# A change to a kernel

A Trainium2 kernel in raw Bass. Each change is traced through the code before it is run; then its result is given, and at the end why.

## The inputs

From the reference program:

~~~python
D_MODEL = 1024
BATCH = 1
SEQ = 1024
DEPTH = 1
DEC_BATCH = 8
DEC_SEQ = 16
PAST_LEN = 256
CHUNK = 64
Q_BLOCK = 128
RET_HEADS = 8
RET_HD = 64
FOX_HEADS = 8
FOX_HD = 64
D_RET = RET_HEADS * RET_HD
D_FOX = FOX_HEADS * FOX_HD
D_MIX = D_RET + D_FOX
IN_COLS = 4 * D_RET + 3 * D_FOX + FOX_HEADS
SPLITS = [D_RET, 2 * D_RET, 3 * D_RET, 4 * D_RET, 4 * D_RET + D_FOX, 4 * D_RET + 2 * D_FOX, 4 * D_RET + 3 * D_FOX]
ROPE_BASE = 10000.0
N_KEYS = 128
N_EXPERTS = N_KEYS * N_KEYS
PEER_HEADS = 8
PEER_DKEY = 256
PEER_HALF = PEER_DKEY // 2
PEER_TOPK = 16
PEER_BLOCK = 128
EPS = 1e-6
kernel_name = 'retention_fox_peer_streaming_step'
F32 = jnp.float32
_drawn_inputs = setup_inputs
def setup_inputs(seed: int = 0) -> dict:
    key = jax.random.key(seed)
    ks = jax.random.split(key, 20)
    nrm = jax.random.normal
    return {
        'x_prompt': nrm(ks[0], (BATCH, SEQ, D_MODEL), F32),
        'x_sample': nrm(ks[1], (DEC_BATCH, DEC_SEQ, D_MODEL), F32),
        'cache_fox_k': nrm(ks[2], (DEPTH, DEC_BATCH, PAST_LEN, FOX_HEADS, FOX_HD), F32),
        'cache_fox_v': nrm(ks[3], (DEPTH, DEC_BATCH, PAST_LEN, FOX_HEADS, FOX_HD), F32),
        'cache_fox_logf': jax.nn.log_sigmoid(2.0 + nrm(ks[4], (DEPTH, DEC_BATCH, PAST_LEN, FOX_HEADS), F32)),
        'state_ret': 0.5 * nrm(ks[5], (DEPTH, DEC_BATCH, RET_HEADS, RET_HD, RET_HD), F32),
        'norm1_g': 1.0 + 0.02 * nrm(ks[6], (DEPTH, D_MODEL), F32),
        'w_in': nrm(ks[7], (DEPTH, D_MODEL, IN_COLS), F32) * (D_MODEL ** -0.5),
        'b_f': 2.0 + 0.5 * nrm(ks[8], (DEPTH, FOX_HEADS), F32),
        'fox_qn_g': 1.0 + 0.02 * nrm(ks[9], (DEPTH, FOX_HEADS, FOX_HD), F32),
        'fox_kn_g': 1.0 + 0.02 * nrm(ks[10], (DEPTH, FOX_HEADS, FOX_HD), F32),
        'ret_out_g': 1.0 + 0.02 * nrm(ks[11], (DEPTH, RET_HEADS, RET_HD), F32),
        'fox_out_g': 1.0 + 0.02 * nrm(ks[12], (DEPTH, FOX_HEADS, FOX_HD), F32),
        'w_out': nrm(ks[13], (DEPTH, D_MIX, D_MODEL), F32) * (D_MIX ** -0.5),
        'norm2_g': 1.0 + 0.02 * nrm(ks[14], (DEPTH, D_MODEL), F32),
        'peer_wq': nrm(ks[15], (DEPTH, D_MODEL, PEER_HEADS * PEER_DKEY), F32) * (D_MODEL ** -0.5),
        'peer_keys': nrm(ks[16], (DEPTH, 2, PEER_HEADS, N_KEYS, PEER_HALF), F32) * (PEER_HALF ** -0.5),
        'peer_u': nrm(ks[17], (DEPTH, N_EXPERTS, D_MODEL), F32) * (D_MODEL ** -0.5),
        'peer_v': nrm(ks[18], (DEPTH, N_EXPERTS, D_MODEL), F32) * (PEER_HEADS ** -0.5),
    }
def setup_inputs(seed=0):
    import zlib
    import numpy as np
    out = dict(_drawn_inputs(seed))
    spreads = {}
    factors = {'fox_qn_g': 3.387,
     'fox_kn_g': 2.723,
     'ret_out_g': 12.222,
     'fox_out_g': 7.645,
     'norm2_g': 7.889}
    for name, (base, spread) in spreads.items():
        noise = np.random.default_rng([zlib.crc32(name.encode()), seed]).standard_normal(out[name].shape)
        drawn = base * np.exp(spread * noise) if base else spread * noise
        out[name] = __import__('jax').numpy.asarray(drawn.astype(out[name].dtype))
    for name, factor in factors.items():
        out[name] = (out[name] * factor).astype(out[name].dtype)
    return out
~~~

## The kernel

This version passes the check below. Parts that the changes do not touch are left out, as marked.

~~~python
import math
import numpy as np
import concourse.bass as bass
from concourse import mybir
from contextlib import ExitStack
F32 = mybir.dt.float32
BF16 = mybir.dt.bfloat16
U32 = mybir.dt.uint32
I32 = mybir.dt.int32
ALU = mybir.AluOpType
ACT = mybir.ActivationFunctionType
AX = mybir.AxisListType
P = 128
D = 1024
KC = D // P
NP_TOK, NB, NS, PAST = 1024, 8, 16, 256
TILES = (NP_TOK + NB * NS) // P
PT = NP_TOK // P
ST = PT
NH, HD = 8, 64
GW = NH * HD
# ... lines 22 to 26 left out
def emit(nc, a):
    ctx = ExitStack()
    with ctx:
        def sb(name, shape, dt=F32):
# ... lines 31 to 33 left out
        M = flat("M", 51488)
# ... lines 35 to 45 left out
        ident = sb("ident", [P, P])
# ... lines 47 to 55 left out
        dec = sb("dec", [P, 2, 2, NH])
# ... lines 57 to 61 left out
        grow = spare[:, GW:GW + D]
# ... lines 63 to 67 left out
        small = sb("small", [P, 64])
# ... lines 69 to 82 left out
                def sem(name):
                    used.append(nc.alloc_semaphore(f"{name}_{len(phases)}"))
                    return used[-1]
# ... lines 86 to 90 left out
        def phase_norm(block, sem, ps):
# ... lines 92 to 98 left out
            xt = Rreg[:, quarter:quarter + TILES * D].rearrange("p (s d) -> p s d", s=TILES)
# ... lines 100 to 117 left out
            def _(sp):
# ... lines 119 to 121 left out
                for t in range(TILES):
                    sp.dma_start(xt[:, t, :], x_rows(t)).then_inc(x_in[t], 16)
                    if t == 0:
                        load_w(RQ, 1, wq_in)
                    if t == 1:
                        for dst, src in turns:
                            sp.dma_start(dst[tuple(slice(None) for _ in dst.shape)], src).then_inc(rot_in, 16)
                for dst, src in loads:
                    sp.dma_start(dst[tuple(slice(None) for _ in dst.shape)], src).then_inc(const_in, 16)
# ... lines 131 to 138 left out
            def _(act):
                act.dma_start(grow1, a["norm1_g"].partition_broadcast(P)
                              .rearrange("p a c -> p (a c)")).then_inc(first_in, 16)
                act.dma_start(ident[:, :], a["c_ident"]).then_inc(first_in, 16)
                def square(t):
# ... lines 144 to 146 left out
                    nc.scalar.activation(junk, xt[:, t, :], ACT.Square, accum_out=small[:, t:t + 1]).then_inc(sq_done, 1)
# ... lines 148 to 257 left out
        def projection(groups, tiles):
            def body(block, sem, ps):
# ... lines 260 to 272 left out
                if with_ff:
                    sq_done, ss_done, rs_done = sem("sq_done"), sem("ss_done"), sem("rs_done")
                    pool_step, out_done = sem("pool_step"), sem("out_done")
# ... lines 276 to 291 left out
                def _(sp):
# ... lines 293 to 304 left out
                    for n, (g, t) in enumerate(steps):
                        if with_ff and n == 6:
                            sp.wait_ge(c_done, 1)
                            sp.dma_start(a["csd"], csum0).then_inc(out_done, 16)
                            sp.wait_ge(ffT, 2)
                            sp.dma_start(a["lft"], lgfT[:, NP_TOK:]).then_inc(out_done, 16)
                            outs += 2
                        if g in (FQ, FK) and with_ff:
                            sp.wait_ge(ev_done, order[n] + 1)
                            src, dk = (qT, "qts") if g == FQ else (kT, "kts")
                            sp.dma_start(a[dk][:, :, t * P:(t + 1) * P], src[:, :, t * P:(t + 1) * P]
                                         ).then_inc(out_done, 16)
# ... lines 317 to 327 left out
                        sp.dma_start(dst, src).then_inc(out_done, 16)
                        outs += 1
                    if with_ff:
                        sp.wait_ge(ff_log, 1)
                        sp.dma_start(a["new_fox_logf_p"][0, 0].rearrange("(t p) h -> p t h", p=P),
                                     lgf[:, 0:PT, :]).then_inc(out_done, 16)
                        sp.dma_start(a["new_fox_logf_s"][0].rearrange("b n h -> (b n) h"),
                                     lgf[:, ST, :]).then_inc(out_done, 16)
                        outs += 2
                    if outs:
                        sp.wait_ge(out_done, 16 * outs)
# ... lines 339 to 341 left out
                def _(pe):
# ... lines 343 to 356 left out
                    for n, (g, t) in enumerate(steps):
# ... lines 358 to 379 left out
                        if with_ff and n == 5:
                            pe.wait_ge(ffT, 1)
                            nc.tensor.transpose(ffpt[:, 0, 0:P], lgf[:, ST, :], ident[:, :]).then_inc(ft_done, 1)
# ... lines 383 to 517 left out
        def phase_retention(block, sem, ps):
# ... lines 519 to 543 left out
            sn_done, sn_out, out_done, oTt, oTm = sem("sn_done"), sem("sn_out"), sem("out_done"), sem("oTt"), sem("oTm")
# ... lines 545 to 553 left out
            def _(sp):
# ... lines 555 to 561 left out
                for s, t in enumerate(ORDER):
                    sp.wait_ge(rg_done, s + 1)
                    sp.dma_start(a["rets"][t], mixo[:, t, 0:GW]).then_inc(out_done, 16)
                    if t in PIECE:
                        r = PIECE[t]
                        sp.wait_ge(sn_out, r + 1)
                        for par in range(2):
                            sp.dma_start(a["new_state_ret_s"][0, :, 2 * r + par].rearrange("b d e -> d b e"),
                                         sadd[64 * par:64 * par + 64, r]).then_inc(out_done, 16)
                        if r == PAIRS - 1:
                            sp.wait_ge(out_done, 16 * (s + 1 + 2 * PAIRS))
                            sp.dma_start(wbuf[:, 1], a["w_in"][0, :, FQ * GW:(FQ + 1) * GW]
                                         .rearrange("(k p) c -> p k c", p=P)).then_inc(fq_in, 16)
                    if t == PT - 1:
                        sp.wait_ge(st_done, PT)
                        for par in range(2):
                            sp.dma_start(a["new_state_ret_p"][0, 0].rearrange("(r q) d e -> q d r e", q=2)[par],
                                         st[64 * par:64 * par + 64]).then_inc(out_done, 16)
                sp.wait_ge(out_done, 16 * (TILES + 2 + 2 * PAIRS))
            @block.tensor
            def _(pe):
                def scores(t, half):
                    s = AT[t]
                    if s >= 1:
                        pe.wait_ge(mask_done, 2 * (s - 1) + half + 1)
# ... lines 587 to 653 left out
                def gate(t, k):
# ... lines 655 to 657 left out
                    if k == 0 and s == 0:
                        pe.wait_ge(wg_in, 16 * KC)
# ... lines 660 to 689 left out
                for c in range(3):
# ... lines 691 to 695 left out
                    for k in range(KC):
                        last = nc.tensor.matmul(ff_bank[c][0:NH, 0:w], ffw[:, k, :], hT[:, k, 512 * c:512 * c + w],
                                                start=(k == 0), stop=(k == KC - 1))
                    last.then_inc(ff_row, 1)
            @block.vector
            def _(dve):
# ... lines 702 to 706 left out
                def mask(t):
                    s = AT[t]
                    for half in range(2):
                        dve.wait_ge(sc_done, 2 * s + half + 1)
# ... lines 711 to 715 left out
                        nc.vector.tensor_tensor(sT[:, s % 2, half], sc[half][:, :, :],
# ... lines 717 to 727 left out
                def spread(r):
# ... lines 729 to 739 left out
                def gated(t):
# ... lines 741 to 744 left out
                    nc.vector.tensor_reduce(small[:, o:o + 8], heads(tmp[:, s % 2, :]), AX.X, ALU.add).then_inc(ss_done, 1)
# ... lines 746 to 753 left out
                    link(nc.vector.tensor_tensor(heads(mixo[:, t, 0:GW]), heads(tmp[:, 4, :]),
                                                 bc(small[:, 32 + o:40 + o].unsqueeze(2), [P, NH, HD]), ALU.mult))
                    dve.sem_inc(rg_done, 1)
                mask(0)
                for s, t in enumerate(ORDER):
# ... lines 759 to 764 left out
                    if s + 1 < TILES and ORDER[s + 1] in PIECE:
                        spread(PIECE[ORDER[s + 1]])
                    gated(t)
            @block.gpsimd
            def _(pool):
                for s in range(TILES):
                    o = 8 * (s % 2)
                    pool.wait_ge(ss_done, s + 1)
                    nc.gpsimd.tensor_scalar(small[:, 16 + o:24 + o], small[:, o:o + 8], 1.0 / HD, EPS,
                                            ALU.mult, ALU.add).then_inc(pool_step, 1)
                    pool.wait_ge(pool_step, s + 1)
                    nc.gpsimd.tensor_tensor(small[:, 32 + o:40 + o], small[:, 16 + o:24 + o], nhalf[:, :], ALU.pow
# ... lines 777 to 805 left out
                act.wait_ge(ff_cp, 3)
        NSEG = 2 * PH
# ... lines 808 to 813 stand in the diff
        FIRST = [FOX.index((g, 0, GT * g)) for g in range(GROUPS)] + [len(FOX)]
        WIDE = [sum(t >= 4 for _, _, t in FOX[:n]) for n in range(len(FOX) + 1)]
# ... lines 816 to 819 left out
        def front_steps():
            rest, choice, banks = [], [], {}
            def add(thread, name, **parts):
                thread.append((name, {e: (p[0], list(p[1:])) for e, p in parts.items()}))
# ... lines 824 to 884 left out
            def values(g, n):
                t, nt = FOX[n][2], len(tiles_of(g))
                add(rest, ("foxv", g, n),
                    pe=(0.1 + 0.33 * (t + 1), ("act", ("foxq" if t >= 4 else "foxp", g, n)),
                        *bank("D", "act", ("foxv", g, n))),
                    act=(0.4, ("pe", ("foxv", g, n))))
                done = n + 1 - FIRST[g]
                if done % (2 * nt) == 0:
                    r = done // (2 * nt) - 1
                    add(rest, ("fout", g, r), pe=(0.9, ("act", ("foxv", g, n)), *bank("C", "dve", ("fout", g, r))),
                        dve=(0.9, ("pe", ("fout", g, r))))
            for g in range(GROUPS):
# ... lines 897 to 939 left out
                def turn_back(i):
                    add(rest, ("hxt", g, i), pe=(2.6, ("dve", ("hxn", g, i)), *bank("AB", "act", ("hxt", g, i))),
                        act=(1.4, ("pe", ("hxt", g, i))),
                        sp=(32.0 if g and i == GT - 1 else 6.0, ("act", ("hxt", g, i))))
                for step in ("n0 t0 n1 m00 t1 n2 m01 m02 m03 a0 m10 t2 x0 m11 m12 b0 m13 a1 "
                             "m20 x1 m21 b1 m22 m23 a2 x2").split():
# ... lines 946 to 952 left out
                    elif kind == "m":
                        q = int(step[2])
                        c, half = divmod(q, 2)
                        held = bank("CD"[c], "dve", ("hadd", g, i)) if half == 0 else []
                        add(rest, ("hmm", g, i, q),
                            pe=(3.8, ("act", ("hturn", g, i)), ("sp", ("hload", g)), *held))
                    elif kind == "a":
                        add(rest, ("hadd", g, i), dve=(1.5, ("pe", ("hmm", g, i, 3))), act=(1.2, ("dve", ("hadd", g, i))),
                            sp=(60.0 if g else 20.0, ("dve", ("hadd", g, i)), ("pe", ("hmm", g, i, 3))))
                        add(rest, ("hpow2", g, i), pool=(1.2, ("act", ("hadd", g, i))))
                    elif kind == "x":
                        old = [("pe", ("hxt", g, i - 2))] if i >= 2 else []
# ... lines 965 to 974 left out
                def score_keys(i):
                    old = [("dve", ("rtop", g, i - 2, 4))] if i >= 2 else []
                    add(rest, ("rscore", g, i), pe=(1.4, ("act", ("rturn", g, i)), ("sp", ("hxt", g, GT - 1)),
                                                    *bank("D", "act", ("rscore", g, i))),
# ... lines 979 to 985 stand in the diff
                            add(rest, ("rload", g, i // GT), sp=(42.0, ("pe", ("rscore", g, i - 1))))
                        data = ("sp", ("hload" if g == 0 else "hadd" if b < 2 else "rload", g)
                                + (() if g == 0 else (GT - 1,) if b < 2 else (b - 1,)))
                        last = [("act", ("hxt", g, block_of(g, i)[1]))]
# ... lines 990 to 1022 left out
        def deal(threads):
# ... lines 1024 to 1028 left out
            due, done, did = {e: [[] for _ in range(count[e] + 1)] for e in engines}, {}, {e: 0 for e in engines}
            landed, dots, tanh, freed = [], [], [], []
            mbytes = {"load": 4.0, "loadq": 0.8, "pload": 3.6, "phts": 1.5, "hload": 5.7, "hadd": 0.5, "hxt": 0.5,
# ... lines 1032 to 1040 left out
            def step_start(e, th):
# ... lines 1042 to 1044 left out
                if any(d not in done for d in need):
                    return None
                return max([free[e]] + [done[d] + 0.1 for d in need])
            def work_ready(e):
# ... lines 1049 to 1051 left out
                if e == "pool":
                    moved = done.get(("act", ("rexp", i // P // GT, i // P % GT)))
                    if moved is None or i >= NR and (i - NR) // 4 >= len(freed):
                        return None
                    empty = 0.0 if i < 5 else done.get(("pe", ("rq", 0, 5 if i < 7 else 7, 1)))
                    if empty is None:
# ... lines 1058 to 1063 stand in the diff
                if e == "pe":
# ... lines 1065 to 1072 stand in the diff
            def hoped(e):
                if e not in ("act", "pe") or 4 * did[e] + 3 >= len(landed):
                    return math.inf
                return max(landed[4 * did[e] + 3] + 1.3, free["dve"]) + (0.5 if e == "act" else 1.2)
            while True:
# ... lines 1078 to 1097 left out
                if th is not None:
# ... lines 1099 to 1102 left out
                    done[(e, name)] = start + parts[e][0]
                    if e == "sp" and landed:
                        backlog += 2.4 * (mbytes[name[0]] + (4.7 if name[0] in ("hadd", "hxt") and name[2] == GT - 1 else 0.0))
# ... lines 1106 to 1127 left out
            assert all(at[e][th] == len(queue[e][th]) for e in engines for th in range(len(threads)))
            return due
# ... lines 1130 to 1136 stand in the diff
            W0 = 26112
            kTg = M[:, W0:W0 + 4096].rearrange("p (r n) -> p r n", r=PAIRS)
            vg = M[:, W0 + 4096:W0 + 8192].rearrange("p (t c) -> p t c", t=PT)
            ck = M[:, W0:W0 + 2048].rearrange("p (s j c) -> p s j c", s=2, j=2)
            cv = M[:, W0 + 2048:W0 + 4096].rearrange("p (s j c) -> p s j c", s=2, j=2)
            vnew = M[0:NS, W0 + 4096:W0 + 8192].rearrange("p (b c) -> p b c", b=NB)
            def wout(g):
                o = W0 if g else 8192
                return M[:, o:o + 8192].rearrange("p (k c) -> p k c", k=KC)
            def wq(g, b):
                o = 4096 * b if g == 0 and b < 2 else W0 + 4096 * (b % 2)
                return M[:, o:o + 4096].rearrange("p (k c) -> p k c", k=KC)
            fq = M[:, 34304:35840].rearrange("p (r n) -> p r n", r=PAIRS)
            mix = M[:, 35840:38912].rearrange("p (t c) -> p t c", t=GT)
            S0 = 38912
            S = M[:, S0:S0 + 10528]
# ... lines 1153 to 1161 left out
            ckT = M[:, 34304:35328].rearrange("p (r n) -> p r n", r=PAIRS)
            psT = M[:, 35328:35712].rearrange("p (j m) -> p j m", j=3)
# ... lines 1164 to 1166 left out
            hTl = [(M[:, 35840:38912], S[:, 0:3072])[i // 3][:, D * (i % 3):D * (i % 3 + 1)].rearrange("p (k n) -> p k n", k=KC)
                   for i in range(LATE)]
            p_out = [M[:, 34304 + GW * i:34304 + GW * (i + 1)] for i in range(2)]
            p_turn = [M[:, 35328:35840], S[:, 7944:8456]]
            p_work, p_gain = S[:, 8456:8968], [S[:, 8968 + GW * i:8968 + GW * (i + 1)] for i in range(2)]
            p_sq = [spare[:, GW + D:], S[:, 9992:10504]]
            pw = [M[:, W0 + 4096 * i:W0 + 4096 * (i + 1)].rearrange("p (k c) -> p k c", k=KC) for i in range(2)]
            mT = S[:, 0:2048].rearrange("p (s k n) -> p s k n", s=2, k=KC)
            xt = S[:, 2048:5120].rearrange("p (i d) -> p i d", i=GT)
            xn = S[:, 5120:7168].rearrange("p (s d) -> p s d", s=2)
            xT = S[:, 7456:10528].rearrange("p (i k n) -> p i k n", i=GT, k=KC)
# ... lines 1178 to 1194 left out
            oh0 = M[:, 8192:9216].rearrange("p (k j) -> p k j", j=TOPK)
            keys2 = S[:, 5904:6928].rearrange("p (s i n) -> p s i n", s=2, i=4)
            keys4 = [M[:, o:o + 1024].rearrange("p (s i n) -> p s i n", s=2, i=4) for o in (37888, 34304)]
            def keysT(g, b):
                return keys2[:, b % 2] if g else keys4[b // 2][:, b % 2]
            sq = spare[:, GW + D:]
# ... lines 1201 to 1212 left out
            EF = ps("ef", [P, 2, 512])
            yp = ps("yp", [P, D])
# ... lines 1215 to 1227 left out
            pnd, ptr, pte, pva = (sem(x) for x in ("pnd", "ptr", "pte", "pva"))
            pt_out, pk_out, pv_out = ([sem(x + "0"), sem(x + "1")] for x in ("pt_out", "pk_out", "pv_out"))
# ... lines 1230 to 1236 stand in the diff
            gate_done, moved, g_moved = sem("gate_done"), sem("moved"), sem("g_moved")
# ... lines 1238 to 1245 stand in the diff
                def load_decay(u):
                    g, h = u // NH, u % NH
# ... lines 1248 to 1259 left out
                def load_hT(part):
                    for i in range(GT * part, GT * part + GT):
                        sp.dma_start(hTl[i].rearrange("p k n -> p (k n)"), a["hts"][GT + i]).then_inc(ph_in[part], 16)
                def load_wout(g, chunks=range(KC)):
                    for k in chunks:
                        sp.dma_start(wout(g)[:, k, :], a["w_out"][0, k * P:(k + 1) * P, :]).then_inc(w_in[k], 16)
                def front(step):
                    kind, g, arg = step[0], step[1], step[2:]
                    if kind == "pload":
                        q = arg[0]
                        if q == 0:
                            sp.wait_ge(q_mm, 10)
# ... lines 1272 to 1278 stand in the diff
                                     .rearrange("(k p) c -> p k c", p=P)).then_inc(pw_in[q % 2], 16)
                        if q == 0:
# ... lines 1281 to 1322 left out
                    elif kind == "loadq":
                        t0 = GT * g
                        if g:
                            sp.wait_ge(gate_done, t0)
                            sp.dma_start(fq, a["qts"][:, :, t0 * P:(t0 + GT) * P]).then_inc(fq_in, 16)
                            sp.dma_start(mix[:, :, 0:GW], a["rets"][t0:t0 + GT].rearrange("t p c -> p t c")
# ... lines 1329 to 1363 left out
                    elif kind == "hload":
                        sp.wait_ge(ofin, 4 * g + 4)
                        for i in range(GT):
# ... lines 1367 to 1369 left out
                            sp.dma_start(xt[:, i, :], src).then_inc(x_in, 16)
# ... lines 1371 to 1375 left out
                    elif kind == "hadd":
                        t = GT * g + arg[0]
                        sp.wait_ge(x1_add, 2 * t + 2)
                        sp.dma_start(a["x1"][t], xt[:, arg[0], :]).then_inc(x1_out, 16)
# ... lines 1380 to 1384 left out
                            load_wq(g, 0)
                            load_wq(g, 1)
# ... lines 1387 to 1393 stand in the diff
                    elif kind == "rload":
                        b = arg[0] + 1
# ... lines 1396 to 1398 left out
                            sp.wait_ge(s_mm, 4 * GT * g + GT * (b - 1))
                            sp.dma_start(keysT(g, b), a["keys_t"][:, 4 * b:4 * b + 4, :]).then_inc(key_in[b], 16)
# ... lines 1401 to 1409 stand in the diff
                             .rearrange("p a c -> p (a c)")).then_inc(g2_in, 16)
                sp.dma_start(e32[:, :], a["c_e32"]).then_inc(e32_in, 16)
                for t in range(TILES):
# ... lines 1413 to 1433 stand in the diff
                sp.wait_ge(pk_out[0], 8 * LATE)
                sp.wait_ge(pk_out[1], 8 * LATE)
# ... lines 1436 to 1438 left out
            def _(pool):
                steps_done = [0]
                def rsqrt(src, dst, scale):
                    nc.gpsimd.tensor_scalar(dst, src, scale, EPS, ALU.mult, ALU.add).then_inc(pstep, 1)
                    steps_done[0] += 1
                    pool.wait_ge(pstep, steps_done[0])
                    return nc.gpsimd.tensor_tensor(dst, dst, nhalf[:, 0:dst.shape[1]], ALU.pow)
                def front(step):
# ... lines 1447 to 1461 left out
                    elif kind == "hpow":
                        i = step[2]
                        pool.wait_ge(hs_done, GT * g + i + 1)
                        rsqrt(small[:, 8 * i:8 * i + 8], small[:, 24 + 8 * i:32 + 8 * i], 1.0 / HD).then_inc(rs_done, 1)
# ... lines 1466 to 1472 stand in the diff
                        pool.wait_ge(moved, 16 * t + 4 * (s + 1))
                    if n >= NR and n % 4 == NR % 4:
# ... lines 1475 to 1486 left out
            def _(act):
# ... lines 1488 to 1519 left out
                def front(step):
# ... lines 1521 to 1549 left out
                    elif kind == "spread":
# ... lines 1551 to 1594 left out
                    elif kind == "hadd":
                        t = GT * g + arg[0]
                        act.wait_ge(x1_add, 2 * t + 2)
                        if t >= 1:
                            act.wait_ge(xsq, t)
                        nc.scalar.activation(xT[:, GT - 1].rearrange("p k n -> p (k n)"), xt[:, arg[0], :], ACT.Square,
                                             accum_out=small[:, 48 + arg[0]:49 + arg[0]]).then_inc(xsq, 1)
                    elif kind == "hxt":
                        t = GT * g + arg[0]
                        act.wait_ge(xt_mm, t + 1)
                        nc.scalar.copy(xT[:, arg[0], 0:4, :], four(half_ab[0]))
                        nc.scalar.copy(xT[:, arg[0], 4:8, :], four(half_ab[1])).then_inc(xT_ev, 1)
# ... lines 1607 to 1618 left out
                    elif kind == "rscore":
# ... lines 1620 to 1623 left out
                        if arg[0] == 0:
                            act.wait_ge(x1_out, 16 * GT * (g + 1))
# ... lines 1626 to 1638 left out
                def spread_x(t, j):
                    if t >= 1:
                        act.wait_ge(dot_done, t * P - 3 + j)
                    for half in range(2):
                        act.wait_ge(rep_mm, 8 * t + 2 * j + half + 1)
                        nc.scalar.copy(xrep[:, j, 512 * half:512 * half + 512], EF[:, half, :]).then_inc(xr_ev, 1)
# ... lines 1645 to 1660 left out
            def _(pe):
# ... lines 1662 to 1710 left out
                def front(step):
                    kind, g, arg = step[0], step[1], step[2:]
                    if kind == "pmm":
                        j, half = arg
# ... lines 1715 to 1746 left out
                    elif kind == "fout":
# ... lines 1748 to 1750 left out
                        for i in range(nt):
                            last = nc.tensor.transpose(four(C)[:, i, :], oTs[:, u % 2, i, :], ident[:, :])
                        last.then_inc(otr_mm, 1)
                    elif kind == "skeys":
                        b = arg[0]
                        if b < NB:
                            pe.wait_ge(ck_in[b % 2], 16 * (b // 2 + 1))
                            claim("AB", kt_ev, b + 1)
                            for r in range(PAIRS):
                                for j in range(2):
                                    last = nc.tensor.transpose(four(half_ab[r // 2])[:, 2 * (r % 2) + j, :],
                                                               ck[:, b % 2, j, r * P:(r + 1) * P], ident[:, :])
                            last.then_inc(kt_mm, 1)
                        if b >= 1:
                            pe.wait_ge(spn, b)
                            claim("D", so_ev, 2 * b)
                            for j in range(2):
                                nc.tensor.transpose(four(Dk)[:, j, :], pns[:, j * P:(j + 1) * P], ident[:, :])
                            nc.tensor.transpose(four(Dk)[0:NS, 2, :], pns[:, PAST:PAST + NS], ident[:, :]).then_inc(st_mm, 1)
# ... lines 1770 to 1799 left out
                    elif kind == "sback":
                        pe.wait_ge(so_ev, 2 * NB)
                        claim("A", fT_ev, 1)
                        for r in range(PAIRS):
                            last = nc.tensor.transpose(four(half_ab[0])[:, r, :], foT[:, r, :], ident[:, :])
                        last.then_inc(fT_mm, 1)
                    elif kind == "hturn":
# ... lines 1807 to 1809 left out
                        for k in range(KC):
                            last = nc.tensor.transpose(four(half_ab[k // 4])[:, k % 4, :],
                                                       mix[:, arg[0], k * P:(k + 1) * P], ident[:, :])
                        last.then_inc(t_mm, 1)
                    elif kind == "hmm":
                        t, (c, half) = GT * g + arg[0], divmod(arg[1], 2)
                        if arg[1] == 0:
                            pe.wait_ge(m_ev, t + 1)
                        if half == 0:
                            claim("CD"[c], x1_add, 2 * t + c + 1)
                        for k in range(4 * half, 4 * half + 4):
                            if arg[0] == 0 and c == 0:
                                pe.wait_ge(w_in[k], 16 * (g + 1))
                            last = nc.tensor.matmul((C, Dk)[c][:, :], mT[:, t % 2, k, :],
                                                    wout(g)[:, k, 512 * c:512 * c + 512],
                                                    start=(k == 0), stop=(k == KC - 1))
                        if half:
                            last.then_inc(y_mm, 1)
                    elif kind == "hxt":
                        t = GT * g + arg[0]
                        pe.wait_ge(xn_done, t + 1)
                        claim("AB", xT_ev, t + 1)
                        for k in range(KC):
                            last = nc.tensor.transpose(four(half_ab[k // 4])[:, k % 4, :],
                                                       xn[:, t % 2, k * P:(k + 1) * P], ident[:, :])
                        last.then_inc(xt_mm, 1)
                    elif kind == "rq":
                        i, half = 4 * GT * g + arg[0], arg[1]
                        b, tt = block_of(g, arg[0])
                        if half == 0:
                            pe.wait_ge(xT_ev, GT * g + tt + 1)
                            pe.wait_ge(wq_in[b], 16 * (g + 1))
                            claim("AB"[i % 2], q_cp, i + 1)
                        for k in range(4 * half, 4 * half + 4):
                            last = nc.tensor.matmul(half_ab[i % 2], xT[:, tt, k, :], wq(g, b)[:, k, :],
                                                    start=(k == 0), stop=(k == KC - 1))
                        if half:
                            last.then_inc(q_mm, 1)
                    elif kind == "rturn":
# ... lines 1849 to 1851 left out
                        for s in range(4):
                            last = nc.tensor.transpose(four(C)[:, s, :], qsb[:, i % 2, s * P:(s + 1) * P], ident[:, :])
                        last.then_inc(qt_mm, 1)
                    elif kind == "rscore":
# ... lines 1856 to 1859 left out
                        claim("D", sc_ev, i + 1)
# ... lines 1861 to 1863 left out
                        last.then_inc(s_mm, 1)
                def fox_bank(n):
# ... lines 1866 to 1893 stand in the diff
                        for step in due["pe"][32 * t + k]:
                            front(step)
# ... lines 1896 to 1902 left out
            def _(dve):
# ... lines 1904 to 1940 left out
                def choose(g, tt, h0, h1, oh):
# ... lines 1942 to 2000 left out
                    for half in range(2):
                        for q in range(TOPK * h0, TOPK * h1, 64):
                            o = oh
                            dl(nc.vector.tensor_tensor(o, bc(cif[:, half, q:q + 64].unsqueeze(2), [P, 64, TOPK]),
# ... lines 2005 to 2010 left out
                            dl(nc.vector.tensor_reduce(sel[:, half, q:q + 64], o, AX.X, ALU.add))
# ... lines 2012 to 2019 left out
                def front(step):
# ... lines 2021 to 2097 left out
                    elif kind == "hsum":
                        t = GT * g + arg[0]
                        dve.wait_ge(sq_done, t + 1)
                        nc.vector.tensor_reduce(small[:, 8 * arg[0]:8 * arg[0] + 8], heads(sq), AX.X, ALU.add
                                                ).then_inc(hs_done, 1)
                    elif kind == "hnorm":
# ... lines 2104 to 2107 left out
                        dl(nc.vector.tensor_tensor(heads(mix[:, i, GW:]), heads(mix[:, i, GW:]),
                                                   bc(small[:, 24 + 8 * i:32 + 8 * i].unsqueeze(2), [P, NH, HD]), ALU.mult))
                        nc.vector.tensor_tensor(mix[:, i, GW:], mix[:, i, GW:], gain_fox[:, :],
                                                ALU.mult).then_inc(mix_done, 1)
                    elif kind == "hadd":
                        t, i = GT * g + arg[0], arg[0]
                        dve.wait_ge(x_in, 16 * GT * (g + 1))
                        for c in range(2):
                            dve.wait_ge(y_mm, 2 * t + c + 1)
                            nc.vector.tensor_tensor(xt[:, i, 512 * c:512 * c + 512], (C, Dk)[c][:, :],
                                                    xt[:, i, 512 * c:512 * c + 512], ALU.add).then_inc(x1_add, 1)
                    elif kind == "hxn":
                        t, i = GT * g + arg[0], arg[0]
                        dve.wait_ge(xrs, t + 1)
                        if i == 0:
# ... lines 2123 to 2130 stand in the diff
                        i, p = arg
                        if g == 0 and i == 0:
# ... lines 2133 to 2138 left out
                    elif kind == "rgate":
# ... lines 2140 to 2142 left out
                        dl(nc.vector.reciprocal(small[:, 56:64], ssum))
                        if t >= 1:
                            dve.wait_ge(g_moved, 16 * t)
                        nc.vector.tensor_tensor(gate[:, :].rearrange("p (h n) -> p h n", h=PH), ef,
                                                bc(small[:, 56:64].unsqueeze(2), [P, PH, TOPK]), ALU.mult
                                                ).then_inc(gate_done, 1)
                def dot(t, s):
                    n = t * P + s
                    dve.wait_ge(uv_in[n % NR], 16 * (n // NR) + 16)
                    if s < 4:
                        dve.wait_ge(xr_ev, 8 * t + 2 * s + 2)
                    row = ring[n % NR][:, 0:D]
# ... lines 2155 to 2157 left out
                def weigh(t, k):
# ... lines 2159 to 2175 left out
                    nc.vector.scalar_tensor_tensor(out=strips[:, n % 2], in0=bc(g[:, 2, :].unsqueeze(2), [P, 4, 32]),
                                                   scalar=1.0, in1=exg[:, :, :], op0=ALU.add, op1=ALU.mult
# ... lines 2178 to 2185 stand in the diff
                            front(step)
                        if t == 0 and s == 0:
                            dve.wait_ge(e32_in, 16)
                        dot(t, s)
                        if s % 4 == 3:
# ... lines 2191 to 2196 stand in the diff
        program(phase_norm)
        program(projection([RK, RV], [TILES] * 3))
# ... lines 2199 to 2202 left out
def shape_constants():
# ... lines 2204 to 2214 left out
    dec = np.stack([np.exp(grown), np.exp(-grown) * HD ** -0.5])
# ... lines 2216 to 2231 left out
    return {
# ... lines 2233 to 2236 left out
        "c_dec": np.ascontiguousarray(dec.transpose(2, 0, 1, 3)).astype(f), "c_sdec": sdec.astype(f),
# ... lines 2238 to 2244 left out
_OUTS = [("y_prompt", (1, NP_TOK, D)), ("y_sample", (NB, NS, D)),
# ... lines 2246 to 2249 left out
def kernel(**inputs):
# ... lines 2251 to 2258 left out
    data["c_wff"] = np.ascontiguousarray(
        np.asarray(inputs["w_in"])[0, :, 7 * GW:].reshape(KC, P, NH).transpose(1, 0, 2))
# ... lines 2261 to 2263 left out
    for name, v in data.items():
        arrays[f"in_{name}"] = v
# ... lines 2266 to 2272 stand in the diff
    emit(nc, a)
    r = _run(nc, [arrays], core_ids=[0])
    return tuple(r.results[0][f"out_{name}"] for name, _ in _OUTS)
~~~

## The check

Each version is built for the chip and then run in the instruction-level simulator with its race detector on. The run must end, and the outputs must be finite and agree with the reference within bounds. A version can fail by a data race, a semaphore race, a deadlock, NaN or inf, wrong values, a read of memory that it has not written, or a refusal by the build. The simulator fills memory that was never written with NaN and refuses most reads of bytes that still belong to an earlier tile.

## Change 1, to the kernel above

~~~diff
--- before.py
+++ after.py
@@ -808,6 +808,7 @@
         GROUPS = 3
         GT = TILES // GROUPS
         NR = 9
+        ROW = P - 20
         def tiles_of(g):
             return [t for t in range(GT * g, GT * g + GT) if t < PT]
         FOX = [(g, h, t) for g in range(GROUPS) for h in range(NH) for t in tiles_of(g)]
@@ -979,7 +980,7 @@
                         act=(0.7, ("pe", ("rscore", g, i)), *old))
                 for i in range(n + 1):
                     if g == 0 and i == 5:
-                        add(rest, ("spread", g), pe=(5.0, ("sp", ("hxt", g, GT - 1))), act=(5.0, ("pe", ("spread", g))))
+                        add(rest, ("spread", g), dve=(1.3, ("sp", ("hxt", g, GT - 1))), pe=(5.0, ("dve", ("spread", g))), act=(5.0, ("pe", ("spread", g))))
                     if i < n:
                         b = block_of(g, i)[0]
                         if g and i % GT == 0 and 1 <= i // GT < 3:
@@ -1058,6 +1059,8 @@
                         return None
                     return max(moved, empty, freed[(i - NR) // 4] if i >= NR else 0.0)
                 if e == "dve":
+                    if i % P == ROW and i // P + 1 < TILES and ("sp", ("hadd", (i // P + 1) // GT, GT - 1)) not in done:
+                        return None
                     return None if i >= len(landed) or summing() else landed[i]
                 if e == "act":
                     return None if 4 * i + 3 >= len(dots) or spreading() else dots[4 * i + 3] + 0.5
@@ -1065,8 +1068,7 @@
                     return None if i >= len(tanh) else tanh[i] + 0.5
                 t, k = divmod(i, 3)
                 need = (P * t + 3, P * t + 3, P * t + 3)[k] if i else -1
-                stored = (("hxt", t // GT, GT - 1) if i == 0 else ("hxt", 0, 0), ("hadd", t // GT, GT - 1),
-                          ("hxt", min(t + 1, TILES - 1) // GT, GT - 1))[k]
+                stored = ("hadd", (min(t + 1, TILES - 1) if k == 2 else 0) // GT, GT - 1)
                 if need >= len(dots) or ("sp", stored) not in done:
                     return None
                 return max(done[("sp", stored)], dots[need] if need >= 0 else 0.0)
@@ -1130,7 +1132,7 @@
         def phase_tail(block, sem, ps):
             ring = [M[:, 2 * i * D:2 * (i + 1) * D] for i in (4, 5, 6, 7, 8, 0, 1, 2, 3)]
             xrep = M[:, 18432:22528].rearrange("p (j d) -> p j d", j=4)
-            xTn = M[:, 22528:23552].rearrange("p (k n) -> p k n", k=KC)
+            x1b = M[:, 22528:23552]
             xb = M[:, 23552:24576]
             idxH = M[:, 24576:25344].bitcast(I32).rearrange("p (t k j) -> p t k j", t=6, j=4)
             gateH = M[:, 25344:26112].rearrange("p (t k j) -> p t k j", t=6, j=4)
@@ -1230,7 +1232,7 @@
             w_in, g2_in = [sem(f"w_in{k}") for k in range(KC)], sem("g2_in")
             sq_done, hs_done, pstep, rs_done, mix_done = (sem(x) for x in ("sq_done", "hs_done", "pstep", "rs_done", "mix_done"))
             t_mm, m_ev, y_mm, x1_add, x1_out = (sem(x) for x in ("t_mm", "m_ev", "y_mm", "x1_add", "x1_out"))
-            xsq, xrs, xn_done, xt_mm, xT_ev, xT_out = (sem(x) for x in ("xsq", "xrs", "xn_done", "xt_mm", "xT_ev", "xT_out"))
+            xsq, xrs, xn_done, xt_mm, xT_ev = (sem(x) for x in ("xsq", "xrs", "xn_done", "xt_mm", "xT_ev"))
             wq_in, key_in = [sem(f"wq_in{b}") for b in range(4)], [sem(f"key_in{b}") for b in range(4)]
             q_mm, q_cp, qt_mm, qT_ev, s_mm, sc_ev = (sem(x) for x in ("q_mm", "q_cp", "qt_mm", "qT_ev", "s_mm", "sc_ev"))
             top_done, sel_done, csub, gexp = (sem(x) for x in ("top_done", "sel_done", "csub", "gexp"))
@@ -1238,8 +1240,9 @@
             uv_in = [sem(f"uv_in{i}") for i in range(NR)]
             dot_done, uv_free, strip_done = sem("dot_done"), sem("uv_free"), sem("strip_done")
             gel1, gel2, elink, e32_in = sem("gel1"), sem("gel2"), sem("elink"), sem("e32_in")
-            xTn_in, rep_mm, xr_ev = sem("xTn_in"), sem("rep_mm"), sem("xr_ev")
-            y_out, xb_in, out_done = sem("y_out"), sem("xb_in"), sem("out_done")
+            x1b_in, x1b_used, row_done = sem("x1b_in"), sem("x1b_used"), sem("row_done")
+            rep_mm, xr_ev, y_out, out_done = sem("rep_mm"), sem("xr_ev"), sem("y_out"), sem("out_done")
+            rst = dec.rearrange("p a b h -> p (a b h)")[:, 0:TILES]
             due = deal(front_steps())
             @block.sync
             def _(sp):
@@ -1272,7 +1275,7 @@
                             sp.wait_ge(s_mm, 8)
                         if q == 1:
                             sp.wait_ge(q_mm, 4 * GT)
-                            sp.wait_ge(xT_out, 16 * GT)
+                            sp.wait_ge(xT_ev, GT)
                         if q == 2:
                             sp.wait_ge(pz, LATE)
                         sp.dma_start(pw[q % 2], a["w_in"][0, :, (FQ + q) * GW:(FQ + q + 1) * GW]
@@ -1387,7 +1390,6 @@
                     elif kind == "hxt":
                         t = GT * g + arg[0]
                         sp.wait_ge(xT_ev, t + 1)
-                        sp.dma_start(a["xts"][t], xT[:, arg[0]].rearrange("p k n -> p (k n)")).then_inc(xT_out, 16)
                         if g and arg[0] == GT - 1:
                             for b in range(2):
                                 sp.dma_start(keysT(g, b), a["keys_t"][:, 4 * b:4 * b + 4, :]).then_inc(key_in[b], 16)
@@ -1401,9 +1403,11 @@
                 def load_cache(b, name, dst, sems):
                     sp.dma_start(dst[:, b % 2], a[name][0, b].rearrange("(j p) h d -> p j (h d)", p=P)
                                  ).then_inc(sems[b % 2], 16)
-                def load_xTn(t):
-                    sp.wait_ge(xT_out, 16 * GT * (t // GT + 1))
-                    sp.dma_start(xTn.rearrange("p k n -> p (k n)"), a["xts"][t]).then_inc(xTn_in, 16)
+                def load_x1(t):
+                    sp.wait_ge(x1_out, 16 * GT * (t // GT + 1))
+                    if t >= 1:
+                        sp.wait_ge(x1b_used, t)
+                    sp.dma_start(x1b, a["x1"][t]).then_inc(x1b_in, 16)
                 for step in due["sp"][0][:1]:
                     front(step)
                 sp.dma_start(grow[:, :], a["norm2_g"].partition_broadcast(P)
@@ -1413,21 +1417,16 @@
                     for step in due["sp"][3 * t][0 if t else 1:]:
                         front(step)
                     if t == 0:
-                        load_xTn(0)
+                        load_x1(0)
                     else:
                         sp.wait_ge(y_out, t)
                         sp.dma_start(a["y_prompt"][0, (t - 1) * P:t * P, :], xb).then_inc(out_done, 16)
                     for step in due["sp"][3 * t + 1]:
                         front(step)
-                    if t >= 1:
-                        sp.wait_ge(out_done, 16 * t)
-                    sp.wait_ge(x1_out, 16 * GT * (t // GT + 1))
-                    sp.dma_start(xb, a["x1"][t]).then_inc(xb_in, 16)
                     for step in due["sp"][3 * t + 2]:
                         front(step)
                     if t + 1 < TILES:
-                        sp.wait_ge(xr_ev, 8 * t + 8)
-                        load_xTn(t + 1)
+                        load_x1(t + 1)
                 sp.wait_ge(y_out, TILES)
                 sp.dma_start(a["y_sample"].rearrange("b t d -> (b t) d"), xb).then_inc(out_done, 16)
                 sp.wait_ge(out_done, 16 * TILES)
@@ -1466,7 +1465,7 @@
                     elif kind == "hpow2":
                         i = step[2]
                         pool.wait_ge(xsq, GT * g + i + 1)
-                        rsqrt(small[:, 48 + i:49 + i], small[:, 51 + i:52 + i], 1.0 / D).then_inc(xrs, 1)
+                        rsqrt(small[:, 48 + i:49 + i], rst[:, GT * g + i:GT * g + i + 1], 1.0 / D).then_inc(xrs, 1)
                 def gather(n):
                     t, s = n // P, n % P
                     if s < 4:
@@ -1866,28 +1865,33 @@
                     return AB[:, :] if FOX[n][2] >= 4 else half_ab[n % 2]
                 def replicate_x(t, j):
                     if j == 0:
-                        pe.wait_ge(xTn_in, 16 * (t + 1))
+                        pe.wait_ge(row_done, t + 1)
                     for half in range(2):
                         piece = 8 * t + 2 * j + half
                         if piece >= 2:
                             pe.wait_ge(xr_ev, piece - 1)
-                        for k in range(4):
-                            for b in range(4):
-                                last = nc.tensor.matmul(EF[32 * b:32 * b + 32, half, k * P:(k + 1) * P],
-                                                        xTn[:, 4 * half + k, 32 * j:32 * j + 32], ident[:, :],
-                                                        start=True, stop=True)
+                        for b in range(4):
+                            last = nc.tensor.matmul(EF[32 * b:32 * b + 32, half, :], ident[:, 32 * j:32 * j + 32],
+                                                    xb[:, 512 * half:512 * half + 512], start=True, stop=True)
                         last.then_inc(rep_mm, 1)
                 def add_v(t, k):
                     n = 32 * t + k
                     if k == 0 and t >= 1:
                         pe.wait_ge(y_out, t)
+                    if k == 0:
+                        pe.wait_ge(x1b_in, 16 * (t + 1))
+                        for c in range(2):
+                            for j in range(4):
+                                last = nc.tensor.matmul(yp[32 * j:32 * j + 32, 512 * c:512 * c + 512], ident[:, 32 * j:32 * j + 32],
+                                                        x1b[:, 512 * c:512 * c + 512], start=True, stop=False)
+                        last.then_inc(x1b_used, 1)
                     pe.wait_ge(strip_done, n + 1)
                     for c in range(2):
                         for j in range(4):
                             last = nc.tensor.matmul(yp[32 * j:32 * j + 32, 512 * c:512 * c + 512],
                                                     strips[:, n % 2, j, :],
                                                     ring[(4 * n + j) % NR][:, D + 512 * c:D + 512 * c + 512],
-                                                    start=(k == 0), stop=(k == 31))
+                                                    start=False, stop=(k == 31))
                     last.then_inc(uv_free, 1)
                 for t in range(TILES):
                     for k in range(32):
@@ -2123,8 +2127,10 @@
                             dve.wait_ge(g2_in, 16)
                         if t >= 2:
                             dve.wait_ge(xt_mm, t - 1)
-                        nc.vector.scalar_tensor_tensor(out=xn[:, t % 2, :], in0=xt[:, i, :], scalar=small[:, 51 + i:52 + i],
+                        nc.vector.scalar_tensor_tensor(out=xn[:, t % 2, :], in0=xt[:, i, :], scalar=rst[:, t:t + 1],
                                                        in1=grow[:, :], op0=ALU.mult, op1=ALU.mult).then_inc(xn_done, 1)
+                    elif kind == "spread":
+                        make_row(0)
                     elif kind == "rtop":
                         top(g, *arg)
                     elif kind == "rcand":
@@ -2178,8 +2184,18 @@
                                                    ).then_inc(strip_done, 1)
                 def finish(t):
                     dve.wait_ge(uv_free, 32 * (t + 1))
-                    dve.wait_ge(xb_in, 16 * t + 16)
-                    nc.vector.tensor_tensor(xb, yp[:, :], xb, ALU.add).then_inc(y_out, 1)
+                    if t + 1 < TILES:
+                        dve.wait_ge(rep_mm, 8 * t + 16)
+                    else:
+                        dve.wait_ge(out_done, 16 * t)
+                    nc.vector.tensor_copy(xb, yp[:, :]).then_inc(y_out, 1)
+                def make_row(t):
+                    dve.wait_ge(x1b_in, 16 * (t + 1))
+                    dve.wait_ge(xrs, t + 1)
+                    if t >= 2:
+                        dve.wait_ge(out_done, 16 * (t - 1))
+                    nc.vector.scalar_tensor_tensor(out=xb, in0=x1b, scalar=rst[:, t:t + 1], in1=grow[:, :],
+                                                   op0=ALU.mult, op1=ALU.mult).then_inc(row_done, 1)
                 for t in range(TILES):
                     for s in range(P):
                         for step in due["dve"][t * P + s]:
@@ -2191,6 +2207,8 @@
                             weigh(t, s // 4)
                         if s == 2 and t >= 1:
                             finish(t - 1)
+                        if s == ROW and t + 1 < TILES:
+                            make_row(t + 1)
                 for step in due["dve"][P * TILES]:
                     front(step)
                 finish(TILES - 1)
@@ -2266,7 +2284,7 @@
         a[name] = nc.dram_tensor(f"in_{name}", v.shape, mybir.dt.from_np(v.dtype), kind="ExternalInput").ap()
     for name, shape in _OUTS:
         a[name] = nc.dram_tensor(f"out_{name}", shape, F32, kind="ExternalOutput").ap()
-    for name, shape in (("x1", (TILES, P, D)), ("xts", (TILES, P, D)), ("hts", (TILES, P, D)), ("rets", (TILES, P, GW)),
+    for name, shape in (("x1", (TILES, P, D)), ("hts", (TILES, P, D)), ("rets", (TILES, P, GW)),
                         ("qts", (P, PAIRS, TILES * P)), ("kts", (P, PAIRS, TILES * P)), ("csd", (NH, NP_TOK)),
                         ("lft", (NH, P))):
         a[name] = nc.dram_tensor(f"{name}_scratch", shape, F32, kind="Internal").ap()
~~~

### Trace

**Step 1. The diff, hunk by hunk.**
- `ROW = P - 20` = 108.
- "spread" gains a dve part: dve, then pe, then act.
- `work_ready`: dve work at `i % P == ROW` needs sp "hadd" of the next tile's group. The sp gates become "hadd" only.
- M[22528:23552] changes from `xTn` to `x1b`.
- Semaphores: `xT_out`, `xTn_in`, `xb_in` go; `x1b_in`, `x1b_used`, `row_done` come. `rst` is nine columns of `dec`.
- sp: `pload` q 1 waits `xT_ev`; the "xts" store goes; `load_x1` replaces `load_xTn`; the load of `xb` and its `out_done` wait go.
- pool: `rsqrt` writes `rst`.
- pe: `replicate_x` reads `xb` through identity columns; `add_v` seeds `yp` with `x1b`.
- dve: `hxn` reads `rst`; `make_row` is new; `finish` copies `yp`.
- The "xts" scratch goes.

**Step 2. Values from `replicate_x`.** The old product was `xTn[:, 4*half+k, 32j:32j+32].T @ ident`, which gives tokens 32j..32j+31 and 128 columns. The new one is `ident[:, 32j:32j+32].T @ xb[:, 512*half:...]`: the same tokens, 512 columns. Output is 32 partitions at 32b, K = 128, N = 512 fp32 = 2048 bytes, one bank of `EF`. `xb` holds `x1b * rst * grow`, the formula of `hxn`. The operands are legal and the values equal.

**Step 3. Seeding `yp`.** For each c and j, an identity product with `start=True, stop=False` goes to quadrant j of bank c; the 32 `strips` products follow with `start=False`. Could one start wipe another group's bits? The Trainium skill's PSUM page bounds the clear to the bank and the quadrants written, and the eight seeds hit eight different pairs. So yp = x1 + sum, and `finish` may copy it without adding. The seed follows `pe.wait_ge(y_out, t)`, so tile t-1's read is over.

**Step 4. `rst` in `dec`.** `dec` is 2·2·8 = 32 columns; nine are used. Pool writes one column per tile, and `make_row` and `hxn` wait `xrs >= t + 1`, so each column is written before it is read. `dec` holds decay constants; its printed declarations and `c_dec` show no tail reader. How `sb` wraps the tensor is not printed, nor are all uses of `dec`.

**Step 5. `x1b`.** `load_x1(0)` waits `x1_out >= 48`, so the DRAM rows have landed. For t = 1 it waits `x1b_used >= 1`, the last seed matmul of tile 0. Could `make_row(0)` still be reading? PE waited `row_done >= 1` before replicating tile 0. Replication must precede `add_v(0, 0)` in the queue, because the first strip follows dot 3, which waits `xr_ev` 8. That closes both readers; the last, t = 8, waits 8 in the same way. Only one load is in flight on `x1b_in`.

**Step 6. `xb`, two writers in turn.**
- Tile 0: `make_row(0)` at "spread", then PE reads.
- `make_row(1)` at s = 108 of tile 0 has no `out_done` wait. Does it overtake the PE reads of row 0? `dot(0, 3)` waited `xr_ev >= 8`, which ACT posts after `rep_mm` 8; closed.
- `finish(0)` at s = 2 of tile 1 waits `rep_mm >= 16`, all of row 1's pieces.
- sp then stores `xb`, `out_done` = 16; `make_row(2)` waits `16 * 1`.
- Middle: `make_row(5)` in tile 4 waits 64, stores of tiles 0..3. `finish(4)` waits `rep_mm >= 48`.
- Last: `finish(7)` waits 72 = 8·9; `finish(8)` waits `out_done >= 128`, eight stores. The final sp wait is 144.

The removed sp wait on `out_done` is thus replaced on DVE. Consecutive stores are also separated: up to t = 8 `y_out` t follows `make_row(t)`, which waited for the preceding store, and `y_out` 9 follows the wait in `finish(8)`, so the shared semaphore never mixes two stores.

**Step 7. Does `finish(t-1)` now wait for something behind itself?** It needs `replicate_x(t, 3)`, whose ACT predecessors need `dot_done` at most t·P-1. Those dots precede `finish`. PE must already replicate before `add_v(t, 0)`, the first PE step to wait on `y_out` t. No cycle there; the exact slot of the calls is left out.

**Step 8. `make_row(t+1)` at s = 108.** It waits `x1b_in`, from sp at the end of iteration t, which needs `y_out` t (s = 2) and `x1b_used` t+1 (strip at s = 3). Both precede 108 in DVE order. Would PE be stuck in `replicate_x(t+1, 0)` first? Dot 108 needs ring row 99 free, so `add_v` k = 24. Piece 2 of the next tile already depended on dot 124, hence on `add_v` 28. Only piece 0 could sit earlier, and its place is unprinted.

**Step 9. sp steps before that load.** Could an sp step in slot 3t+2 wait on DVE work after `make_row`? The sp work for k = 2 becomes ready at dot P·t+3 and once "hadd" is dealt; later DVE work lies about a hundred dots on. The gate at ROW returns `landed[i]`, not a maximum with the time of "hadd". So if "hadd" came right at ROW, `make_row` could be dealt ahead of `hxn`, and sp "hxt" ahead of the load would then close a cycle through `hxn`. That needs a group's last "hadd" as late as s = 108 of the tile before the group, while the score and top steps of its first tile must still precede that tile's gathers. The lines that pick the next step are left out; this is a residual risk, not a shown failure.

**Step 10. Start-up.** dve "spread" needs sp "hxt" (0, 2); `load_x1(0)` is ready after "hadd" (0, 2) and waits only `x1_out`. PE "spread" follows the dve part. `make_row` is defined before the loop that calls `front`. `g2_in` was waited in an earlier `hxn` on the same queue.

**Step 11. Removed store of `xT`.** `pload` q 1 needed its end because the store read `xT`. With no store, `xT_ev >= 3` covers ACT's writes and `q_mm >= 12` covers PE's reads.

**Step 12. Weighing.** No printed line races or gives a wrong number. The riskiest new access is `make_row` over `xb`, closed by `out_done >= 16*(t-1)`, and for t = 1 by the `xr_ev` wait in `dot`. What remains is a deadlock from the dealt order (steps 8 and 9), which needs unprinted timing. A pass is forecast.

Verdict before the run: it passes the check (chance of passing: 80 in 100).

### Result

The version passed the check.

## Why change 1 passed

A near version failed with a data race:

~~~text
RaceCondition: Single-core race (core 0)
WRITE(M) without proper synchronization with prior op READ(M) that updates out_done_5 to 128, but this WRITE only waited on out_done_5 >= 112. The prior op is SDMA packets on HWDGE queue of SP (qSPDynamicHW) engines 0,1,2,3,4,5,6,7,8,9,10,11,12,13,14,15 (#267 on engine 0).
Prior Instruction I-2643 :  SP DMACopy wait:S[y_out_5]>=8 out=[dt.float32@out_y_prompt_set+917504:[[1024, 128], [1, 1024]]] in=[dt.float32@M_set+23552:[[51488, 128], [1, 1024]]] queue=qSPDynamicHW mode=Copy oob_is_err=True cce_op=AluOpType.bypass single_packet=False ant_dge_precooked=True  update:S[out_done_5]+=16
[cut]
~~~

From that version to this one:

~~~diff
--- before.py
+++ after.py
@@ -2187,4 +2187,6 @@
                     if t + 1 < TILES:
                         dve.wait_ge(rep_mm, 8 * t + 16)
+                    else:
+                        dve.wait_ge(out_done, 16 * t)
                     nc.vector.tensor_copy(xb, yp[:, :]).then_inc(y_out, 1)
                 def make_row(t):
~~~

The easiest place to break is reuse of `xb`. SP stores each output tile from it, while DVE writes it in both `make_row` and `finish`.

For tiles 0 to 7 the store of the preceding tile is covered before `finish(t)`. `make_row(t + 1)` runs earlier on DVE and, from its argument 2 up, waits for `out_done` of 16·t (the code's `16 * (t - 1)` with t + 1 as its argument). So `make_row(8)` waits 112, which covers the stores of tiles 0 to 6, and `finish(7)` may then write.

`finish(8)` has no `make_row(9)` in front of it. The store of tile 7, which brings `out_done` to 128, would be uncovered. The `else` branch closes this with `dve.wait_ge(out_done, 16 * t)`, 16·8 = 128.

The near version lacks that branch. Its message names the store: `wait:S[y_out_5]>=8`, at offset 917504 = 7·131072, which is tile 7. It says the later WRITE "only waited on out_done_5 >= 112". The writing instruction is cut from the message; it is likely the `tensor_copy` of `finish(8)`, since the two versions differ only there.

The deciding rule comes from the message and the code: a write over a DMA's source must wait for that DMA's full count where nothing else shows that DMA complete. The Trainium skill's DMA page agrees that only the full count means completion.

The trace in hindsight. The forecast was right. Step 6 decided it: "`finish(8)` waits `out_done >= 128`, eight stores" is the wait that the near version lacks, though step 12 ranks `make_row` as the riskiest access.

Step 8 is false in "Only piece 0 could sit earlier": piece 1 waits `xr_ev` at piece − 1, a count the previous tile's copies already give, so pieces 0 and 1 could. Its "(strip at s = 3)" is off too: in `add_v` the seeds that raise `x1b_used` stand before the `strip_done` wait.

Steps 4, 7, 8 and 9 leaned on left-out lines, and the risk in step 9 was a guess. The pass settles those doubts for the dealt order in the simulator; a chip is not run.

To carry over. When one buffer becomes both a producer's row and the DMA's output staging, check the last trip by itself: the wait that protects the buffer may sit in a next-tile step that the last tile never runs.
